# A change to a kernel

A Trainium2 kernel in Tile. Each change is traced through the code before it is run; then its result is given, and at the end why.

## The inputs

From the reference program:

~~~python
D_MODEL = 1024
BATCH = 1
SEQ = 1024
DEPTH = 1
DEC_BATCH = 8
DEC_SEQ = 1
PAST_LEN = 2048
PAGE_SIZE = 128
WINDOW = 128
ATT_BLOCK = 128
HEAD_DIM = 64
N_Q_HEADS = 8
N_KV_HEADS = 2
GQA_GROUP = N_Q_HEADS // N_KV_HEADS
ATT_WIDTH = N_Q_HEADS * HEAD_DIM
KV_WIDTH = N_KV_HEADS * HEAD_DIM
N_BUCKETS = 32
MAX_DISTANCE = WINDOW
M_HEADS = 4
M_DV = (D_MODEL // 2) // M_HEADS
M_DK = M_DV // 2
M_WIDTH = M_HEADS * M_DV
M_QK_WIDTH = M_HEADS * M_DK
MLSTM_CHUNK = 64
D_FF = -(-8 * D_MODEL // (3 * 256)) * 256
N_IN = ATT_WIDTH + 2 * KV_WIDTH + 2 * M_QK_WIDTH + 2 * M_WIDTH + 2 * M_HEADS + 2 * D_MODEL
EPS = 1e-6
NEG = -1e30
kernel_name = 'hybrid_swa_sink_mlstm_decoder_step'
_drawn_inputs = setup_inputs
def setup_inputs(seed: int = 0) -> dict:
    key = jax.random.key(seed)
    ks = jax.random.split(key, 24)
    f32 = jnp.float32
    def nrm(k, shape, scale):
        return scale * jax.random.normal(k, shape, f32)
    win_buf = min(WINDOW, PAST_LEN)
    b_if = jnp.stack([nrm(ks[9], (DEPTH, M_HEADS), 0.1),
                      jnp.linspace(3.0, 6.0, M_HEADS)[None, :] + nrm(ks[10], (DEPTH, M_HEADS), 0.1)], axis=1)
    return {
        'x_prompt': nrm(ks[0], (BATCH, SEQ, D_MODEL), 1.0),
        'x_sample': nrm(ks[1], (DEC_BATCH, DEC_SEQ, D_MODEL), 1.0),
        'cache_k_win': nrm(ks[2], (DEPTH, DEC_BATCH, win_buf, N_KV_HEADS, HEAD_DIM), 1.0),
        'cache_v_win': nrm(ks[3], (DEPTH, DEC_BATCH, win_buf, N_KV_HEADS, HEAD_DIM), 1.0),
        'state_mlstm_C': nrm(ks[4], (DEPTH, DEC_BATCH, M_HEADS, M_DV, M_DK), 0.1),
        'state_mlstm_n': nrm(ks[5], (DEPTH, DEC_BATCH, M_HEADS, M_DK), 0.1),
        'state_mlstm_m': nrm(ks[6], (DEPTH, DEC_BATCH, M_HEADS), 1.0),
        'rel_bias': nrm(ks[7], (N_BUCKETS, N_Q_HEADS), 0.1),
        'w_in': nrm(ks[8], (DEPTH, D_MODEL, N_IN), D_MODEL ** -0.5),
        'b_if': b_if,
        'sinks': nrm(ks[11], (DEPTH, N_Q_HEADS), 0.5),
        'g_attn_norm': 1.0 + nrm(ks[12], (DEPTH, D_MODEL), 0.05),
        'g_head': 1.0 + nrm(ks[13], (DEPTH, M_WIDTH), 0.05),
        'w_att_out': nrm(ks[14], (DEPTH, ATT_WIDTH, D_MODEL), ATT_WIDTH ** -0.5),
        'w_mlstm_out': nrm(ks[15], (DEPTH, M_WIDTH, D_MODEL), M_WIDTH ** -0.5),
        'w_out': nrm(ks[16], (DEPTH, D_MODEL, D_MODEL), D_MODEL ** -0.5),
        'g_ffn_norm': 1.0 + nrm(ks[17], (DEPTH, D_MODEL), 0.05),
        'w_gate': nrm(ks[18], (DEPTH, D_MODEL, D_FF), D_MODEL ** -0.5),
        'w_up': nrm(ks[19], (DEPTH, D_MODEL, D_FF), D_MODEL ** -0.5),
        'w_down': nrm(ks[20], (DEPTH, D_FF, D_MODEL), D_FF ** -0.5),
        'g_final': 1.0 + nrm(ks[21], (D_MODEL,), 0.05),
    }
def setup_inputs(seed=0):
    import zlib
    import numpy as np
    out = dict(_drawn_inputs(seed))
    spreads = {}
    factors = {'rel_bias': 7.089, 'sinks': 8.0, 'g_head': 3.493}
    for name, (base, spread) in spreads.items():
        noise = np.random.default_rng([zlib.crc32(name.encode()), seed]).standard_normal(out[name].shape)
        drawn = base * np.exp(spread * noise) if base else spread * noise
        out[name] = __import__('jax').numpy.asarray(drawn.astype(out[name].dtype))
    for name, factor in factors.items():
        out[name] = (out[name] * factor).astype(out[name].dtype)
    return out
~~~

## The kernel

This version passes the check below. Parts that the changes do not touch are left out, as marked.

~~~python
import math
from contextlib import ExitStack
import numpy as np
import concourse.bass as bass
import concourse.tile as tile
from concourse import mybir
from concourse._compat import with_exitstack
F32 = mybir.dt.float32
F32R = mybir.dt.float32r
BF16 = mybir.dt.bfloat16
AF = mybir.ActivationFunctionType
ALU = mybir.AluOpType
AX = mybir.AxisListType
PSUM = bass.MemoryType.PSUM
DRAM = bass.MemoryType.DRAM
P = 128
D = 1024
NP = 1024
NS = 8
NT = NP + NS
CW = 344
NCH = 3
KD = D // P
NB = NP // P
DFF = 2816
NEG = -1e30
EPS = 1e-6
PARTS = [5, 5, 5, 5, 2]
FIRST = 4
PER_M = 3.1
PER_A = 5.5
ET = mybir.EngineType
IN_ORDER = (ET.PE, ET.SP, ET.Pool)
C_Q, C_K, C_V, C_MQ, C_MK, C_MV, C_O, C_I, C_GA, C_GM = (
    0, 512, 640, 768, 1024, 1280, 1792, 2304, 2312, 3336)
def _bucket(dist):
    n = np.maximum(dist, 0)
    nf = np.maximum(n, 1).astype(np.float32)
    big = 16 + (np.log(nf / np.float32(16)) / np.float32(math.log(8.0)) * np.float32(16)).astype(np.int32)
    return np.where(n < 16, n, np.minimum(big, 31))
# ... lines 41 to 58 left out
def decoder_step(ctx, tc, x_prompt, x_sample, cache_k, cache_v, st_c, st_n, st_m, rel_bias, w_in, b_if, sinks,
# ... lines 60 to 63 left out
    kp = ctx.enter_context(tc.tile_pool(name="kp", bufs=1))
    up = ctx.enter_context(tc.tile_pool(name="up", bufs=20))
    hp = ctx.enter_context(tc.tile_pool(name="hp", bufs=4))
    tp = ctx.enter_context(tc.tile_pool(name="tp", bufs=11))
    wp = ctx.enter_context(tc.tile_pool(name="wp", bufs=2))
    mp = ctx.enter_context(tc.tile_pool(name="mp", bufs=2))
    pg = ctx.enter_context(tc.tile_pool(name="pg", bufs=3, space=PSUM))
    pa = ctx.enter_context(tc.tile_pool(name="pa", bufs=3, space=PSUM))
    pt = ctx.enter_context(tc.tile_pool(name="pt", bufs=2, space=PSUM))
    dp = ctx.enter_context(tc.tile_pool(name="dp", bufs=1, space=DRAM))
    def U(name, dt=F32, shape=None):
        return up.tile(shape or [P, NT], dt, tag="u", name=name)
    def T(name, shape, dt=F32):
        return tp.tile(shape, dt, tag="t", name=name)
    def S(name, shape, bufs=None):
        return mp.tile(shape, F32, tag="s_" + name, name=name, **({"bufs": bufs} if bufs else {}))
    def ps_g(name):
        return pg.tile([P, 512], F32, tag="g", name=name)
    def ps_a(name):
        return pa.tile([P, 512], F32, tag="a", name=name)
    def ps_t(name):
        return pt.tile([P, 512], F32, tag="t", name=name)
    def tt(eng, out, a, b, op):
        return eng.tensor_tensor(out=out, in0=a, in1=b, op=op)
    x_tok = [x_prompt[0, t * P:(t + 1) * P, :] for t in range(NB)] + [x_sample.rearrange("b s d -> (b s) d")]
    rows = [P] * NB + [NS]
    xs = []
    cst = kp.tile([P, 512], F32, name="cst")
    graw = kp.tile([12, P], F32, name="graw")
    ident, maskT, ones, grp4 = (cst[:, i * 128:(i + 1) * 128] for i in range(4))
    eps_t = kp.tile([P, 1], F32, name="eps_t")
    dve.memset(eps_t, EPS)
    nhalf = kp.tile([P, 4], F32, name="nhalf")
    dve.memset(nhalf, -0.5)
    warm = kp.tile([P, 1], F32, name="warm")
    act.activation(warm, eps_t, AF.Sqrt)
    gbc = U("gbc", shape=[P, D])
    act.dma_start(cst, c0)
    for t in range(NB + 1):
        xt = U(f"x{t}", shape=[P, D])
        sp.dma_start(xt[0:rows[t], :], x_tok[t])
        xs.append(xt)
        if t == 0:
            act.dma_start(gbc, g_attn[0].partition_broadcast(P))
    class Slice:
        def __init__(self, name, nk, srcs, width=P):
            self.name, self.nk, self.srcs, self.width = name, nk, srcs, width
        def view(self, t):
            return t[:, 0:self.nk * self.width].rearrange("p (k c) -> p k c", c=self.width)
        own = False
        def load(self):
            self.st = U("ws_" + self.name, shape=[P, 8 * P]) if self.own else wp.tile([P, 8 * P], F32, tag="ws", name="ws_" + self.name)
            for dst, src in self.srcs:
                sp.dma_start(dst(self.view(self.st)), src)
        def parts(self):
            if self.own:
                return [U(n + self.name, F32R, [P, 8 * P]) for n in ("wh_", "wl_")]
            return [wp.tile([P, 8 * P], F32R, tag=n, name=n + "_" + self.name) for n in ("wh", "wl")]
        def split(self):
            hi, lo = self.parts()
            n = self.nk * self.width
            m = 1 if n < 1024 else 2
            for i in range(m):
                ns = slice(i * n // m, (i + 1) * n // m)
                split(hi[:, ns], lo[:, ns], self.st[:, ns])
            self.w = self.view(hi), self.view(lo)
    whole = lambda t: t
    def wcols(w, r0, nk, c, name, width=P):
        return Slice(name, nk, [(whole, w[r0:r0 + nk * P, c:c + width].rearrange("(k p) c -> p k c", p=P))], width=width)
    def gemm(ps, w, rhs, cs, tick=None):
        n = len(rhs)
        o = ps[:, 0:cs.stop - cs.start]
# ... lines 136 to 145 left out
    def split(hi, lo, src):
        act.activation(hi, src, AF.Copy)
        tt(dve, lo, src, hi.bitcast(F32), ALU.subtract)
    wi = w_in[0]
    def head_slice(base, name):
        return wcols(wi, 0, KD, base, name)
    def q_slice(i):
        def src(kv):
            a = C_Q + kv * 256 + i * 64
            return wi[:, a:a + 64].rearrange("(k p) c -> p k c", p=P)
        return Slice(f"q{i}", KD, [(lambda t: t[:, :, 0:64], src(0)), (lambda t: t[:, :, 64:128], src(1))])
    class GateSlice(Slice):
        def __init__(self):
            Slice.__init__(self, "if", KD, [(whole, wi[:, C_I:C_I + 8].rearrange("(k p) c -> p k c", p=P))], width=8)
        def split(self):
            big, hi = self.parts()
            pool.memset(big.bitcast(F32), 0.0)
            split(hi[:, 0:64], hi[:, 64:128], self.st[:, 0:64])
            big = big.rearrange("p (k c) -> p k c", c=P)
            for q in range(4):
                dve.tensor_copy(big[:, :, 32 * q:32 * q + 4],
                                hi[:, 64 * (q // 2):64 * (q // 2) + 64].rearrange("p (k c) -> p k c", c=8)[:, :, 4 * (q % 2):4 * (q % 2) + 4].bitcast(F32))
            self.w = (big,)
    def att_slice(j):
        def src(kv):
            return w_att[0][kv * 256:kv * 256 + 256, j * P:(j + 1) * P].rearrange("(i d) c -> d i c", d=64)
        return Slice(f"wa{j}", 4, [(lambda t: t[0:64], src(0)), (lambda t: t[64:128], src(1))])
    class Side:
        def __init__(self):
            self.gens = []
        def add(self, *g):
            self.gens.extend(g)
        def step(self, n):
            while n > 0 and self.gens:
                try:
                    next(self.gens[0])
                    n -= 1
                except StopIteration:
                    self.gens.pop(0)
        def drain(self):
            self.step(1 << 30)
    side = Side()
    class Tile:
        def __init__(self, prods, evac, per=0.0, before=None, pre=None):
            self.prods, self.evac, self.per, self.before, self.pre = prods, evac, per, before, pre
    def run(tiles, jobs, tail):
        sl = [p[0] for t in tiles for p in t.prods] + tail
# ... lines 193 to 208 left out
        for n, (t, c) in enumerate(jobs):
# ... lines 210 to 217 left out
            def tick():
                acc[0] += rate
                if acc[0] >= 1.0 - 1e-9:
                    acc[0] -= 1.0
                    side.step(1)
            pss = []
            for i, (w, rhs) in enumerate(tile_.prods):
# ... lines 225 to 227 left out
                if last[t] == n and splits and not w.own:
                    splits.pop(0).split()
                    if loads:
                        loads.pop(0).load()
            tile_.evac(c, *pss)
    def call(f, *a):
        f(*a)
        yield
    hhw = [hp.tile([P, 4, NT], F32R, tag="h", name=f"hh{g}") for g in range(2)]
    hlw = [hp.tile([P, 4, NT], F32R, tag="h", name=f"hl{g}") for g in range(2)]
    h = [(hhw[k // 4][:, k % 4, :], hlw[k // 4][:, k % 4, :]) for k in range(KD)]
    tiles, jobs, tail = [], [], []
    def norm_tile(t):
        n = rows[t]
        xt = xs[t]
        ss = S("xss", [P, 1], 4)
        jk = T(f"xq{t}", [P, D], BF16)
        act.activation(jk[0:n, :], xt[0:n, :], AF.Square, accum_out=ss[0:n, :])
        act.activation(ss[0:n, :], ss[0:n, :], AF.Sqrt, bias=eps_t[0:n, :], scale=1.0 / D)
        dve.reciprocal(out=ss[0:n, :], in_=ss[0:n, :])
        dve.scalar_tensor_tensor(out=xt[0:n, :], in0=xt[0:n, :], scalar=ss[0:n, 0:1], in1=gbc[0:n, :], op0=ALU.mult, op1=ALU.mult)
        ts_ = slice(t * P, t * P + n)
        for g in range(2):
            tps = (ps_t if t % 2 else ps_a)(f"xT{t}_{g}")
            v = tps.rearrange("p (k t) -> p k t", k=4)[:, :, 0:n]
            for j in range(4):
# ... lines 254 to 257 left out
    gcol = kp.tile([P, 12], F32, name="gcol")
    def gcol_job():
        gps = ps_t("gps")
        pe.transpose(gps[:, 0:12], graw, ident[0:12, 0:12])
        dve.tensor_copy(gcol, gps[:, 0:12])
        yield
    gb = kp.tile([P, 1], F32, name="gb")
# ... lines 265 to 268 left out
    def if_evac(c, ps):
        cs = slice(c * CW, (c + 1) * CW)
        t = S("sg1", [P, CW], 2)
        act.activation(t[0:4, :], ps[64:68, 0:CW], AF.Identity, bias=gb[64:68, :])
        act.activation(t[32:36, :], ps[96:100, 0:CW], AF.Identity, bias=gb[96:100, :])
        tt(dve, igr[0:4, cs], ps[0:4, 0:CW], t[0:4, :], ALU.add)
        tt(dve, ra[32:36, cs], ps[32:36, 0:CW], t[32:36, :], ALU.add)
# ... lines 276 to 278 left out
    def gate_rows():
        q4 = slice(32, 36)
        z, e, w1, l1 = ra, rb_, rc, rd_
# ... lines 282 to 286 left out
        dve.reciprocal(out=w1[q4, :], in_=w1[q4, :])
# ... lines 288 to 297 left out
        mprev = kp.tile([4, 8], F32, name="mprev")
# ... lines 299 to 304 left out
        bme = kp.tile([4, 8], F32, name="bme")
# ... lines 306 to 314 left out
        dec = kp.tile([4, 8], F32, name="dec")
        tt(dve, dec, mprev, bme, ALU.add)
        act.activation(dec, dec, AF.Exp)
        d_bm = dp.tile([4, NP], F32, name="d_bm")
        d_dec = dp.tile([4, 8], F32, name="d_dec")
        pool.dma_start(d_bm, bm[h4, 0:NP])
        pool.dma_start(d_dec, dec)
        d_int = dp.tile([4, NP], F32, name="d_int")
        pool.dma_start(d_int, rw[64:68, 0:NP])
        decc = kp.tile([P, 2, 8], F32, name="decc")
# ... lines 325 to 328 left out
        cols = kp.tile([P, NB, 4, 4], F32, name="cols")
# ... lines 330 to 338 left out
        gs = kp.tile([NS, 8], F32, name="gs")
# ... lines 340 to 342 left out
    cst_c = [kp.tile([P, P + 1], F32, name=f"cst{j}") for j in range(2)]
    def mlstm_z(c):
        t0 = slice(c * P, (c + 1) * P)
        bmb = T(f"bmb{c}", [P, 4, P])
        pool.dma_start(bmb, rows_out[0][:, t0].partition_broadcast(P))
        kq = T(f"kq{c}", [P, 4, P])
        if c > 0:
            iv = rows_out[4].rearrange("(j u) t -> u j t", u=2)[:, :, t0]
            for u in range(2):
                pool.dma_start(kq[64 * u:64 * u + 64, 2:4, :], iv[u].unsqueeze(0).to_broadcast([64, 2, P]))
        return bmb, kq
    def mlstm_a(c, st):
        bmb, kq = st
        t0 = slice(c * P, (c + 1) * P)
# ... lines 357 to 381 left out
        return bmb, va, kq, kw, col
    def mlstm_b(c, st):
        bmb, va, kq, kw, col = st
        num = T(f"num{c}", [P, 2, 2, P + 1])
# ... lines 386 to 394 left out
        return num.rearrange("p j u v -> p (j u) v"), va, kw, col
    def mlstm_u(c, st):
        num, va, kw, col = st
        for j in range(2):
            ups = ps_a(f"mu{c}_{j}")
            for u in range(2):
                pe.matmul(ups[64 * u:64 * u + 64, 0:129], kw[:, 2 * j + u, :], va[:, 2 * j + u, :], start=True, stop=True)
            if c == 0:
                dve.tensor_copy(cst_c[j], ups[:, 0:129])
            else:
                dve.scalar_tensor_tensor(out=cst_c[j], in0=cst_c[j], scalar=rows_out[1][:, j, c:c + 1], in1=ups[:, 0:129],
                                         op0=ALU.mult, op1=ALU.add)
        return num, col
    def mlstm_c(c, st):
# ... lines 409 to 412 left out
        dve.reciprocal(out=rd, in_=rd)
        sq = S("msq", [P, 4])
        jk = mp.tile([P, P], BF16, tag="s_jk", name=f"mj{c}")
# ... lines 416 to 422 left out
        return num
    def mlstm_d(c, num):
        t0 = slice(c * P, (c + 1) * P)
        hps = ps_t(f"mh{c}")
        for hd in range(4):
            pe.transpose(hps[:, hd * P:(hd + 1) * P], num[:, hd, 0:P], ident)
        for hd in range(4):
            act.copy(hm[hd][:, t0], hps[:, hd * P:(hd + 1) * P])
    def mlstm_state_out():
        for j in range(2):
            ps = ps_t(f"co{j}")
            pe.transpose(ps[:, 0:P], cst_c[j][:, 0:P], ident)
            o = T("co", [P, P])
            act.copy(o, ps[:, 0:P])
            sp.dma_start(p_c[0, 0, 2 * j:2 * j + 2].rearrange("h v d -> v h d"), o.rearrange("p (h d) -> p h d", d=64))
            sp.dma_start(p_n[0, 0, 2 * j:2 * j + 2].rearrange("h (d o) -> (h d) o", o=1), cst_c[j][:, P:P + 1])
    def mlstm_sample():
# ... lines 440 to 447 left out
        ps2 = ps_t("sp2")
# ... lines 449 to 451 left out
        dq = dp.tile([NS, 4, 64], F32, name="dq")
        dk = dp.tile([NS, 4, 64], F32, name="dk")
        dv = dp.tile([NS, 512], F32, name="dv")
        dg = dp.tile([2, NS, 4], F32, name="dg")
# ... lines 456 to 464 left out
        v = S("sv", [P, 32], 1)
        g = S("sg", [P, 3], 1)
        rep = lambda a, m: a.unsqueeze(1).to_broadcast([32, 4, m])
        pool.dma_start(q, rep(dq.rearrange("b h d -> (b h) d"), 64))
        pool.dma_start(k, rep(dk.rearrange("b h d -> (b h) d"), 64))
        pool.dma_start(n0, rep(st_n[0].rearrange("b h d -> (b h) d"), 64))
        pool.dma_start(v, dv.rearrange("b (g v) -> (b g) v", v=32))
        for i in range(2):
            pool.dma_start(g[:, i:i + 1], rep(dg[i].rearrange("b (h o) -> (b h) o", o=1), 1))
        pool.dma_start(g[:, 2:3], rep(st_m[0].rearrange("b (h o) -> (b h) o", o=1), 1))
        yield
        cc = U("scc", shape=[P, 1024])
        cc2 = U("scc2", shape=[P, 1024])
        t1 = U("st1", shape=[P, 1024])
        cr = st_c[0].rearrange("b h (u v) d -> (b h u) (v d)", v=32)
        so = s_c[0].rearrange("b h (u v) d -> (b h u) (v d)", v=32)
        cs = [cc, cc2]
        for i in range(2):
            sp.dma_start(cs[i], cr[:, i * 1024:(i + 1) * 1024])
        w = S("sw", [P, 4], 1)
        tt(dve, w[:, 0:1], g[:, 2:3], g[:, 1:2], ALU.add)
        tt(dve, w[:, 1:2], w[:, 0:1], g[:, 0:1], ALU.max)
        sp.dma_start(s_m[0].rearrange("b (h o) -> (b h) o", o=1), w[:, 1:2].rearrange("(g u) o -> g u o", u=4)[:, 0, :])
# ... lines 488 to 497 left out
        for i in range(2):
            t3 = t1.rearrange("p (v d) -> p v d", d=64)
            c3 = cs[i].rearrange("p (v d) -> p v d", d=64)
            tt(dve, t3, v[:, 16 * i:16 * i + 16].unsqueeze(2).to_broadcast(b3), k.unsqueeze(1).to_broadcast(b3), ALU.mult)
            dve.scalar_tensor_tensor(out=cs[i], in0=cs[i], scalar=w[:, 0:1], in1=t1, op0=ALU.mult, op1=ALU.add)
            sp.dma_start(so[:, i * 1024:(i + 1) * 1024], cs[i])
            tt(dve, t3, c3, q.unsqueeze(1).to_broadcast(b3), ALU.mult)
            dve.tensor_reduce(num[:, 16 * i:16 * i + 16], t3, axis=AX.X, op=ALU.add)
        yield
        den = S("sden", [P, 2], 1)
        qn = S("sqn", [P, 64], 1)
        tt(dve, qn, n0, q, ALU.mult)
        dve.tensor_reduce(den[:, 0:1], qn, axis=AX.X, op=ALU.add)
        dve.scalar_tensor_tensor(out=den[:, 0:1], in0=den[:, 0:1], scalar=-1.0, in1=den[:, 0:1], op0=ALU.mult, op1=ALU.max)
        tt(dve, den[:, 0:1], den[:, 0:1], w[:, 3:4], ALU.max)
        dve.reciprocal(out=den[:, 0:1], in_=den[:, 0:1])
        dve.tensor_scalar(num, num, den[:, 0:1], None, op0=ALU.mult)
        act.activation(v, num, AF.Square, accum_out=den[:, 1:2])
        for _ in range(6):
            yield
        ps = ps_t("sps")
        pe.matmul(ps[:, 0:1], grp4, den[:, 1:2], start=True, stop=True)
        dve.tensor_scalar(den[:, 1:2], ps[:, 0:1], 1.0 / P, EPS, op0=ALU.mult, op1=ALU.add)
        tt(pool, den[:, 1:2], den[:, 1:2], nhalf[:, 0:1], ALU.pow)
        dve.tensor_scalar(num, num, den[:, 1:2], None, op0=ALU.mult)
        hr = T("shr", [NS, 512])
        dh = dp.tile([P, 32], F32, name="dh")
        pool.dma_start(dh, num)
        pool.dma_start(hr, dh.rearrange("(b g) v -> b (g v)", b=NS))
        for _ in range(7):
            yield
        ps4 = ps_t("sph")
        for j in range(4):
            pe.transpose(ps4[:, j * NS:(j + 1) * NS], hr[:, j * P:(j + 1) * P], ident[0:NS, 0:NS])
        for j in range(4):
            act.copy(hm[j][:, sc], ps4[:, j * NS:(j + 1) * NS])
    qT = [U(f"q{i}") for i in range(4)]
    kT = U("kT")
    vT = U("vT")
    biasp = [U(f"bias{kv}", shape=[P, 4, 256]) for kv in range(2)]
    sink = kp.tile([P, 8], F32, name="sink")
    nsink = kp.tile([P, 8], F32, name="nsink")
    sinks_s = kp.tile([64, 1], F32, name="sinks_s")
    bias_s = kp.tile([64, P], F32, name="bias_s")
    def bias_tables():
        oh = U("oh", shape=[P, 640])
        pool.dma_start(oh, c1)
        yield
        rb = kp.tile([33, 8], F32, name="rb")
        pool.memset(rb[32:33, :], 1.0)
        pool.dma_start(rb[0:32, :], rel_bias)
        yield
        yield
        rb8 = kp.tile([32, 8, 8], F32, name="rb8")
        dve.tensor_copy(rb8, rb[0:32, :].unsqueeze(1).to_broadcast([32, 8, 8]))
        pool.dma_start(sink, sinks[0].partition_broadcast(P))
        dve.tensor_scalar(nsink, sink, -1.0, None, op0=ALU.mult)
        for b in range(NS):
            pool.dma_start(sinks_s[8 * b:8 * b + 8, :], sinks[0].rearrange("(h o) -> h o", o=1))
        ps = ps_t("bt")
        pe.matmul(ps[0:8, 0:384], rb, oh[0:33, 0:384], start=True, stop=True)
        trow = T("trow", [8, 384])
        dve.tensor_copy(trow, ps[0:8, 0:384])
        d_t = dp.tile([8, 384], F32, name="d_t")
        pool.dma_start(d_t, trow)
        for _ in range(5):
            yield
        for kv in range(2):
            for g in range(2):
                br_ = T(f"brev{kv}{g}", [P, 2, 256])
                for u in range(2):
                    r = d_t[4 * kv + 2 * g + u, :]
                    pool.dma_start(br_[:, u, :], bass.AP(r.tensor, r.offset, [[1, P], [1, 256]]))
                psr = ps_t(f"br{kv}{g}")
                pe.matmul(psr, oh[:, 512:640], br_.rearrange("p u k -> p (u k)"), start=True, stop=True)
                act.copy(biasp[kv][:, 2 * g:2 * g + 2, :], psr.rearrange("p (u k) -> p u k", k=256))
                yield
        ps2 = ps_t("bts")
        pe.matmul(ps2[0:64, 0:P], rb8.rearrange("p b h -> p (b h)"), oh[0:32, 384:512], start=True, stop=True)
        dve.tensor_copy(bias_s, ps2[0:64, 0:P])
    yat = qT
    vtok = U("vtok", shape=[P, NB, P])
    def v_tokens():
        for g in range(2):
            ps = ps_t(f"vt{g}")
            for j in range(4):
                b = 4 * g + j
                pe.transpose(ps[:, j * P:(j + 1) * P], vT[:, b * P:(b + 1) * P], ident)
            act.copy(vtok[:, 4 * g:4 * g + 4, :], ps.rearrange("p (b d) -> p b d", d=P))
        sp.dma_start(p_vw[0, 0].rearrange("t k d -> t (k d)"), vtok[:, NB - 1, :])
        ps = ps_t("kt")
        pe.transpose(ps[:, 0:P], kT[:, NP - P:NP], ident)
        o = T("co", [P, P])
        act.copy(o, ps[:, 0:P])
        sp.dma_start(p_kw[0, 0].rearrange("t k d -> t (k d)"), o)
    def attn_a(i, bp):
        prs = [T(f"ap{i}_{bp}_{kv}", [P, 2, 256]) for kv in range(2)]
        pr = lambda n, nk: prs[n // 2][:, n % 2, 0:nk]
# ... lines 596 to 620 left out
        dve.reciprocal(out=sm, in_=sm)
# ... lines 622 to 624 left out
        return prs, nks
    def attn_c(i, bp, st):
        prs, nks = st
        pTs = []
# ... lines 629 to 643 left out
        return pTs, nks
    def attn_d(i, bp, st):
        pTs, nks = st
        yps = ps_a(f"ay{i}_{bp}")
        for u in range(2):
            b, nkb = 2 * bp + u, nks[u] // P
            for kb in range(nkb):
                for kv in range(2):
                    o = 64 * kv
                    c = (2 * kv + kb) * P
                    pe.matmul(yps[o:o + 64, u * P:(u + 1) * P], vtok[:, b + 1 - nkb + kb, o:o + 64], pTs[u][:, c:c + P],
                              start=(kb == 0), stop=(kb == nkb - 1))
        act.copy(yat[i][:, 2 * bp * P:(2 * bp + 2) * P], yps[:, 0:256])
    def skewed(units, stages, offs):
        st = {}
        for t in range(len(units) + offs[-1]):
            for o, f in zip(offs, stages):
                if 0 <= t - o < len(units):
                    u = units[t - o]
                    st[u] = f(*u) if o == 0 else f(*u, st[u])
                    yield
    def among(main, sub, every):
        n = 0
        for _ in main:
            n += 1
            if n % every == 0:
                next(sub, None)
            yield
        yield from sub
    def attn_sample():
# ... lines 674 to 678 left out
        ps = ps_t("snew")
# ... lines 680 to 685 left out
        for dst, src, o in ((s_kw, cache_k, 0), (s_vw, cache_v, P)):
            pool.dma_start(dst[0, :, 0:P - 1], src[0, :, 1:P])
            pool.dma_start(dst[0, :, P - 1].rearrange("b k d -> b (k d)"), new[:, o:o + P])
        yield
        kst = U("kst", shape=[P, NS, P])
        for g in range(2):
            ps = ps_t(f"kst{g}")
            for j in range(4):
                pe.transpose(ps[:, j * P:(j + 1) * P], ks[:, 4 * g + j, :], ident)
            act.copy(kst[:, 4 * g:4 * g + 4, :], ps.rearrange("p (b d) -> p b d", d=P))
        qb = S("qb", [P, NS, 8], 1)
        pool.memset(qb, 0.0)
        for i in range(4):
            dve.tensor_copy(qb[0:64, :, i], qT[i][0:64, sc])
            dve.tensor_copy(qb[64:128, :, 4 + i], qT[i][64:128, sc])
        yield
        ps = ps_t("ssT")
        for b in range(NS):
            pe.matmul(ps[:, 8 * b:8 * b + 8], kst[:, b, :], qb[:, b, :], start=True, stop=True)
        sT = S("sT", [P, 64], 1)
        act.copy(sT, ps[:, 0:64])
        ps = ps_t("ss")
        pe.transpose(ps[0:64, 0:P], sT, ident)
        pr = S("spr", [64, P], 1)
        c = S("sc4", [64, 4], 1)
        dve.tensor_tensor_reduce(out=pr, in0=ps[0:64, 0:P], in1=bias_s, scale=1.0, scalar=NEG, op0=ALU.add, op1=ALU.max,
                                 accum_out=c[:, 0:1])
        tt(dve, c[:, 0:1], c[:, 0:1], sinks_s, ALU.max)
        tt(dve, c[:, 2:3], sinks_s, c[:, 0:1], ALU.subtract)
        dve.tensor_scalar(c[:, 0:1], c[:, 0:1], -1.0, None, op0=ALU.mult)
        act.activation(pr, pr, AF.Exp, bias=c[:, 0:1], accum_out=c[:, 1:2])
        act.activation(c[:, 2:3], c[:, 2:3], AF.Exp)
        tt(dve, c[:, 1:2], c[:, 1:2], c[:, 2:3], ALU.add)
        dve.reciprocal(out=c[:, 1:2], in_=c[:, 1:2])
        dve.tensor_scalar(pr, pr, c[:, 1:2], None, op0=ALU.mult)
        yield
        ps = ps_t("spt")
        pe.transpose(ps[:, 0:64], pr, ident[0:64, 0:64])
        pT = S("spT", [P, 64], 1)
        act.copy(pT, ps[:, 0:64])
        yield
        ps = ps_t("spv")
        for b in range(NS):
            pe.matmul(ps[:, 8 * b:8 * b + 8], vs[:, b, :], pT[:, 8 * b:8 * b + 8], start=True, stop=True)
        pv = ps[:, 0:64].rearrange("p (b h) -> p h b", h=8)
        for i in range(4):
            dve.tensor_copy(yat[i][0:64, sc], pv[0:64, i, :])
            dve.tensor_copy(yat[i][64:128, sc], pv[64:128, 4 + i, :])
    def w1(base, name):
        return wcols(wi, 0, KD, base, name)
    def plain(sl, dst, scale, per, before=None):
        def evac(c, ps):
            act.activation(dst[:, c * CW:(c + 1) * CW], ps[:, 0:CW], AF.Copy, scale=scale)
        tiles.append(Tile([(sl, h)], evac, per, before))
    rows_out = []
    def rows_job():
        g = gate_rows()
        next(g)
        for _ in range(8):
            yield
        rows_out.extend(next(g))
        yield
    side.add(*[call(norm_tile, t) for t in range(3, NB + 1)])
    tiles.append(Tile([(GateSlice(), h)], if_evac, 1))
    plain(w1(C_MQ, "mq0"), mq[0], 1.0, 1)
    plain(w1(C_MQ + P, "mq1"), mq[1], 1.0, 1)
    plain(w1(C_MK, "mk0"), mk[0], 0.125, 1)
    plain(w1(C_MK + P, "mk1"), mk[1], 0.125, 1.5, lambda: side.add(gcol_job(), rows_job(), bias_tables()))
    for j in range(4):
        plain(w1(C_MV + j * P, f"mv{j}"), mv[j], 1.0, 1)
    plain(w1(C_K, "k"), kT, 1.0, PER_M, lambda: side.add(skewed([(c,) for c in range(NB)], [mlstm_z, mlstm_a, mlstm_b, mlstm_u, mlstm_c, mlstm_d], [0, 1, 2, 2, 3, 4]),
                                                    call(mlstm_state_out)))
    plain(w1(C_V, "v"), vT, 1.0, PER_M)
    for i in range(4):
        plain(q_slice(i), qT[i], 0.125, PER_M)
    def sigmoid_exp(dst, ps):
        act.activation(dst, ps, AF.Exp, scale=-1.0)
        dve.tensor_scalar(dst, dst, 1.0, None, op0=ALU.add)
        dve.reciprocal(out=dst, in_=dst)
    def attn_start():
        side.drain()
        ms = mlstm_sample()
        next(ms)
        v_tokens()
        main = skewed([(i, bp) for i in range(4) for bp in range(4)], [attn_a, attn_c, attn_d], [0, 2, 3])
        side.add(among(among(main, ms, 1), attn_sample(), 6))
    sgs = kp.tile([P, 4, NS], F32, name="sgs")
    def o_tile(j):
        def evac(c, ps):
            a = c * CW
            n = min(CW, NP - a)
            sg = S("sg1", [P, CW], 2)
            sigmoid_exp(sg, ps[:, 0:CW])
            dve.scalar_tensor_tensor(out=hm[j][:, a:a + n], in0=hm[j][:, a:a + n], scalar=gcol[:, 8 + j:9 + j], in1=sg[:, 0:n], op0=ALU.mult, op1=ALU.mult)
            if n < CW:
                dve.tensor_copy(sgs[:, j, :], sg[:, n:CW])
        return Tile([(w1(C_O + j * P, f"o{j}"), h)], evac, PER_A, attn_start if j == 0 else None)
    tiles.extend(o_tile(j) for j in range(4))
    ym, ya, mixm, mixed = [], [], [None] * KD, []
    def pair_split(dst, src):
        def pre(c):
            if c == 0:
                dst.extend((U(f"{src[0].name[:2]}h{j}", F32R), U(f"{src[0].name[:2]}l{j}", F32R)) for j in range(4))
            cs = slice(c * CW, (c + 1) * CW)
            for j in range(4):
                split(dst[j][0][:, cs], dst[j][1][:, cs], src[j][:, cs])
        return pre
    def gm_tile(j):
        def before():
            mixm[j] = U(f"mixm{j}")
            if j == 0:
                side.drain()
                for i in range(4):
                    dve.scalar_tensor_tensor(out=hm[i][:, NP:NT], in0=hm[i][:, NP:NT], scalar=gcol[:, 8 + i:9 + i], in1=sgs[:, i, :],
                                             op0=ALU.mult, op1=ALU.mult)
        def evac(c, ps, ps2):
            cs = slice(c * CW, (c + 1) * CW)
            sg = S("sg1", [P, CW], 2)
            act.activation(sg, ps[:, 0:CW], AF.Sigmoid)
            tt(dve, mixm[j][:, cs], ps2[:, 0:CW], sg, ALU.mult)
        return Tile([(w1(C_GM + j * P, f"gm{j}"), h), (wcols(w_ml[0], 0, 4, j * P, f"wm{j}"), ym)], evac, 0, before, pair_split(ym, hm) if j == 0 else None)
    tiles.extend(gm_tile(j) for j in range(KD))
    def mix_split(j, c):
        cs = slice(c * CW, (c + 1) * CW)
        split(mixed[j][0][:, cs], mixed[j][1][:, cs], mixm[j][:, cs])
    def ga_tile(j):
        def before():
            if j == KD - 1:
                xr_load(0)
        def evac(c, ps, ps2):
            cs = slice(c * CW, (c + 1) * CW)
            sg = S("sg1", [P, CW], 2)
            act.activation(sg, ps[:, 0:CW], AF.Sigmoid)
            tt(dve, sg, ps2[:, 0:CW], sg, ALU.mult)
            tt(dve, mixm[j][:, cs], mixm[j][:, cs], sg, ALU.add)
        return Tile([(w1(C_GA + j * P, f"ga{j}"), h), (att_slice(j), ya)], evac, 0, before, pair_split(ya, yat) if j == 0 else None)
# ... lines 822 to 824 left out
    def xr_load(half):
        for t in range(NB + 1):
            xr[t] = T(f"xr{t}_{half}", [P, 512])
            sp.dma_start(xr[t][0:rows[t], :], x_tok[t][:, half * 512:(half + 1) * 512])
# ... lines 829 to 845 left out
    rr = [None]
    ssq = [None]
    def ffn_split(j, c):
        cs = slice(c * CW, (c + 1) * CW)
        g = gcol[:, j:j + 1]
        act.activation(f[j][0][:, cs], x1[j][:, cs], AF.Copy, scale=g)
        dve.scalar_tensor_tensor(out=f[j][1][:, cs], in0=x1[j][:, cs], scalar=g, in1=f[j][0][:, cs].bitcast(F32),
                                 op0=ALU.mult, op1=ALU.subtract)
    def wo_start():
        g = [[hp.tile([P, 4, NT], F32R, tag="h", name=f"m{n}{i}") for i in range(2)] for n in "hl"]
        mixed.extend((g[0][k // 4][:, k % 4, :], g[1][k // 4][:, k % 4, :]) for k in range(KD))
        side.add(residual())
    def wo_tile(j):
        def before():
            if j == 0:
                wo_start()
                ssq[0] = U("ssq")
        def evac(c, ps):
            cs = slice(c * CW, (c + 1) * CW)
            tt(dve, x1[j][:, cs], ps[:, 0:CW], x1[j][:, cs], ALU.add)
            if j == 0:
                act.activation(ssq[0][:, cs], x1[j][:, cs], AF.Square)
            else:
                sg = S("sg1", [P, CW], 2)
                act.activation(sg, x1[j][:, cs], AF.Square)
                tt(dve, ssq[0][:, cs], ssq[0][:, cs], sg, ALU.add)
        def pre(c):
            for k in range(KD):
                mix_split(k, c)
            if c == 0:
                side.step(1)
        return Tile([(wcols(w_out[0], 0, KD, j * P, f"wo{j}"), mixed)], evac, 0.8, before, pre if j == 0 else None)
    tiles.extend(wo_tile(j) for j in range(KD))
    def ffn_start():
        side.drain()
        g = [[hp.tile([P, 4, NT], F32R, tag="h", name=f"f{n}{i}") for i in range(2)] for n in "hl"]
        f.extend((g[0][k // 4][:, k % 4, :], g[1][k // 4][:, k % 4, :]) for k in range(KD))
    def rr_job(c):
        if c == 0:
            rr[0] = U("rr")
        cs = slice(c * CW, (c + 1) * CW)
        ps = ps_t(f"rr{c}")
        pe.matmul(ps[:, 0:CW], ones, ssq[0][:, cs], start=True, stop=True)
        act.activation(rr[0][:, cs], ps[:, 0:CW], AF.Sqrt, bias=eps_t, scale=1.0 / D)
        dve.reciprocal(out=rr[0][:, cs], in_=rr[0][:, cs])
    def up_tile(m, ac):
        def before():
            if m == 0:
                ffn_start()
                rr_job(0)
                rr_job(1)
                side.add(call(rr_job, 2))
            ac.append((U(f"ah{m}", F32R), U(f"al{m}", F32R)))
        def pre(c):
            for j in range(KD):
                ffn_split(j, c)
        def evac(c, ps, ps2):
            ah, al = ac[-1]
            cs = slice(c * CW, (c + 1) * CW)
            z = S("sg1", [P, CW], 2)
            tt(dve, z, ps[:, 0:CW], rr[0][:, cs], ALU.mult)
            act.activation(z, z, AF.Silu)
            u = S("sg2", [P, CW], 2)
            tt(dve, u, ps2[:, 0:CW], rr[0][:, cs], ALU.mult)
            tt(dve, u, u, z, ALU.mult)
            split(ah[:, cs], al[:, cs], u)
        return Tile([(wcols(w_gate[0], 0, KD, m * P, f"wg{m}"), f), (wcols(w_up[0], 0, KD, m * P, f"wu{m}"), f)], evac, 1, before, pre if m == 0 else None)
    def down_tile(m0, nm, j, ac):
        def evac(c, ps):
            cs = slice(c * CW, (c + 1) * CW)
            tt(dve, x1[j][:, cs], ps[:, 0:CW], x1[j][:, cs], ALU.add)
        return Tile([(wcols(w_down[0], m0 * P, nm, j * P, f"wd{m0}_{j}"), ac)], evac)
    m0 = 0
    for nm in PARTS:
# ... lines 920 to 933 left out
    def finish(t):
        n = rows[t]
        ot = U(f"yo{t}", shape=[P, D])
        ss = S("fss", [P, 3], 3)
        pss = []
        for g in range(2):
            ps = (ps_t if t % 2 else ps_a)(f"yt{t}_{g}")
            for j in range(4):
                k = 4 * g + j
                pe.transpose(ps[0:n, j * P:(j + 1) * P], x1[k][:, t * P:t * P + n], ident)
            act.activation(ot[0:n, g * 512:(g + 1) * 512], ps[0:n, :], AF.Square, accum_out=ss[0:n, g:g + 1])
            pss.append(ps)
            if g == 0:
                yield
        tt(dve, ss[0:n, 2:3], ss[0:n, 0:1], ss[0:n, 1:2], ALU.add)
        act.activation(ss[0:n, 2:3], ss[0:n, 2:3], AF.Sqrt, bias=eps_t[0:n, :], scale=1.0 / D)
        dve.reciprocal(out=ss[0:n, 2:3], in_=ss[0:n, 2:3])
        for g in range(2):
            gs = slice(g * 512, (g + 1) * 512)
            dve.scalar_tensor_tensor(out=ot[0:n, gs], in0=pss[g][0:n, :], scalar=ss[0:n, 2:3], in1=gf[0:n, gs],
                                     op0=ALU.mult, op1=ALU.mult)
        (sp if t % 2 == 0 else act).dma_start(y_tok[t], ot[0:n, :])
# ... lines 956 to 972 left out
    for i in nc.cur_bb.bb.instructions:
        if i.engine in IN_ORDER:
            if i.engine in order:
                tc.add_manual_dep(i, order[i.engine].name, mybir.DependencyInfo(mybir.DependencyClass.NoSync, mybir.DependencyReason.DATA),
                                  reason="program order")
            order[i.engine] = i
_INS = ['x_prompt', 'x_sample', 'cache_k_win', 'cache_v_win', 'state_mlstm_C', 'state_mlstm_n', 'state_mlstm_m',
        'rel_bias', 'w_in', 'b_if', 'sinks', 'g_attn_norm', 'g_head', 'w_att_out', 'w_mlstm_out', 'w_out',
        'g_ffn_norm', 'w_gate', 'w_up', 'w_down', 'g_final', 'c0', 'c1']
_OUTS = [((1, 1024, 1024), 'float32'), ((8, 1, 1024), 'float32'),
# ... lines 983 to 986 left out
def kernel(**inputs):
# ... lines 988 to 996 left out
    for name in _INS:
        a = _np.ascontiguousarray(inputs[name])
        arrays[f"in_{name}_dram"] = a
        args.append(nc.dram_tensor(f"in_{name}_dram", a.shape, _mybir.dt.from_np(a.dtype), kind="ExternalInput").ap())
    for i, (shape, dtype) in enumerate(_OUTS):
        dt = _mybir.dt.from_np(_np.dtype(dtype))
        args.append(nc.dram_tensor(f"out_{i}_dram", shape, dt, kind="ExternalOutput").ap())
# ... lines 1004 to 1008 left out
~~~

## The check

Each version is built for the chip and then run in the instruction-level simulator with its race detector on. The run must end, and the outputs must be finite and agree with the reference within bounds. A version can fail by a data race, a semaphore race, a deadlock, NaN or inf, wrong values, a read of memory that it has not written, or a refusal by the build. The simulator fills memory that was never written with NaN and refuses most reads of bytes that still belong to an earlier tile. Tile gives a tile its slot at its first write; tiles of one tag take their slots in the order in which the code first writes them, while other ready work may be reordered; a deadlock over slots is found when the kernel is built.

## Change 1, to the kernel above

~~~diff
--- before.py
+++ after.py
@@ -27,8 +27,9 @@
 EPS = 1e-6
 PARTS = [5, 5, 5, 5, 2]
 FIRST = 4
-PER_M = 3.1
-PER_A = 5.5
+PER_M = 4.3
+WARM = 24
+PER_A = 3.0
 ET = mybir.EngineType
 IN_ORDER = (ET.PE, ET.SP, ET.Pool)
 C_Q, C_K, C_V, C_MQ, C_MK, C_MV, C_O, C_I, C_GA, C_GM = (
@@ -91,12 +92,16 @@
     cst = kp.tile([P, 512], F32, name="cst")
     graw = kp.tile([12, P], F32, name="graw")
     ident, maskT, ones, grp4 = (cst[:, i * 128:(i + 1) * 128] for i in range(4))
-    eps_t = kp.tile([P, 1], F32, name="eps_t")
-    dve.memset(eps_t, EPS)
     nhalf = kp.tile([P, 4], F32, name="nhalf")
     dve.memset(nhalf, -0.5)
     warm = kp.tile([P, 1], F32, name="warm")
-    act.activation(warm, eps_t, AF.Sqrt)
+    dve.memset(warm, 0.0)
+    act.activation(warm, warm, AF.Exp)
+    wz = kp.tile([P, 512], BF16, name="wz")
+    dve.memset(wz, 0.0)
+    wps = ps_g("warm")
+    for _ in range(WARM):
+        pe.matmul(wps, wz[:, 0:P], wz, start=True, stop=True)
     gbc = U("gbc", shape=[P, D])
     act.dma_start(cst, c0)
     for t in range(NB + 1):
@@ -233,6 +238,9 @@
     def call(f, *a):
         f(*a)
         yield
+    def rstd(v):
+        dve.tensor_scalar(v, v, 1.0 / D, EPS, op0=ALU.mult, op1=ALU.add)
+        tt(pool, v, v, nhalf[0:v.shape[0], 0:v.shape[1]], ALU.pow)
     hhw = [hp.tile([P, 4, NT], F32R, tag="h", name=f"hh{g}") for g in range(2)]
     hlw = [hp.tile([P, 4, NT], F32R, tag="h", name=f"hl{g}") for g in range(2)]
     h = [(hhw[k // 4][:, k % 4, :], hlw[k // 4][:, k % 4, :]) for k in range(KD)]
@@ -243,8 +251,7 @@
         ss = S("xss", [P, 1], 4)
         jk = T(f"xq{t}", [P, D], BF16)
         act.activation(jk[0:n, :], xt[0:n, :], AF.Square, accum_out=ss[0:n, :])
-        act.activation(ss[0:n, :], ss[0:n, :], AF.Sqrt, bias=eps_t[0:n, :], scale=1.0 / D)
-        dve.reciprocal(out=ss[0:n, :], in_=ss[0:n, :])
+        rstd(ss[0:n, :])
         dve.scalar_tensor_tensor(out=xt[0:n, :], in0=xt[0:n, :], scalar=ss[0:n, 0:1], in1=gbc[0:n, :], op0=ALU.mult, op1=ALU.mult)
         ts_ = slice(t * P, t * P + n)
         for g in range(2):
@@ -465,14 +472,15 @@
         v = S("sv", [P, 32], 1)
         g = S("sg", [P, 3], 1)
         rep = lambda a, m: a.unsqueeze(1).to_broadcast([32, 4, m])
-        pool.dma_start(q, rep(dq.rearrange("b h d -> (b h) d"), 64))
-        pool.dma_start(k, rep(dk.rearrange("b h d -> (b h) d"), 64))
         pool.dma_start(n0, rep(st_n[0].rearrange("b h d -> (b h) d"), 64))
-        pool.dma_start(v, dv.rearrange("b (g v) -> (b g) v", v=32))
+        pool.dma_start(g[:, 2:3], rep(st_m[0].rearrange("b (h o) -> (b h) o", o=1), 1))
+        yield
         for i in range(2):
             pool.dma_start(g[:, i:i + 1], rep(dg[i].rearrange("b (h o) -> (b h) o", o=1), 1))
-        pool.dma_start(g[:, 2:3], rep(st_m[0].rearrange("b (h o) -> (b h) o", o=1), 1))
-        yield
+        pool.dma_start(k, rep(dk.rearrange("b h d -> (b h) d"), 64))
+        yield
+        pool.dma_start(q, rep(dq.rearrange("b h d -> (b h) d"), 64))
+        pool.dma_start(v, dv.rearrange("b (g v) -> (b g) v", v=32))
         cc = U("scc", shape=[P, 1024])
         cc2 = U("scc2", shape=[P, 1024])
         t1 = U("st1", shape=[P, 1024])
@@ -481,6 +489,8 @@
         cs = [cc, cc2]
         for i in range(2):
             sp.dma_start(cs[i], cr[:, i * 1024:(i + 1) * 1024])
+        for _ in range(3):
+            yield
         w = S("sw", [P, 4], 1)
         tt(dve, w[:, 0:1], g[:, 2:3], g[:, 1:2], ALU.add)
         tt(dve, w[:, 1:2], w[:, 0:1], g[:, 0:1], ALU.max)
@@ -501,9 +511,10 @@
             tt(dve, t3, v[:, 16 * i:16 * i + 16].unsqueeze(2).to_broadcast(b3), k.unsqueeze(1).to_broadcast(b3), ALU.mult)
             dve.scalar_tensor_tensor(out=cs[i], in0=cs[i], scalar=w[:, 0:1], in1=t1, op0=ALU.mult, op1=ALU.add)
             sp.dma_start(so[:, i * 1024:(i + 1) * 1024], cs[i])
+            yield
             tt(dve, t3, c3, q.unsqueeze(1).to_broadcast(b3), ALU.mult)
             dve.tensor_reduce(num[:, 16 * i:16 * i + 16], t3, axis=AX.X, op=ALU.add)
-        yield
+            yield
         den = S("sden", [P, 2], 1)
         qn = S("sqn", [P, 64], 1)
         tt(dve, qn, n0, q, ALU.mult)
@@ -513,7 +524,7 @@
         dve.reciprocal(out=den[:, 0:1], in_=den[:, 0:1])
         dve.tensor_scalar(num, num, den[:, 0:1], None, op0=ALU.mult)
         act.activation(v, num, AF.Square, accum_out=den[:, 1:2])
-        for _ in range(6):
+        for _ in range(2):
             yield
         ps = ps_t("sps")
         pe.matmul(ps[:, 0:1], grp4, den[:, 1:2], start=True, stop=True)
@@ -524,7 +535,7 @@
         dh = dp.tile([P, 32], F32, name="dh")
         pool.dma_start(dh, num)
         pool.dma_start(hr, dh.rearrange("(b g) v -> b (g v)", b=NS))
-        for _ in range(7):
+        for _ in range(4):
             yield
         ps4 = ps_t("sph")
         for j in range(4):
@@ -686,7 +697,8 @@
         for dst, src, o in ((s_kw, cache_k, 0), (s_vw, cache_v, P)):
             pool.dma_start(dst[0, :, 0:P - 1], src[0, :, 1:P])
             pool.dma_start(dst[0, :, P - 1].rearrange("b k d -> b (k d)"), new[:, o:o + P])
-        yield
+        for _ in range(6):
+            yield
         kst = U("kst", shape=[P, NS, P])
         for g in range(2):
             ps = ps_t(f"kst{g}")
@@ -699,11 +711,13 @@
             dve.tensor_copy(qb[0:64, :, i], qT[i][0:64, sc])
             dve.tensor_copy(qb[64:128, :, 4 + i], qT[i][64:128, sc])
         yield
+        yield
         ps = ps_t("ssT")
         for b in range(NS):
             pe.matmul(ps[:, 8 * b:8 * b + 8], kst[:, b, :], qb[:, b, :], start=True, stop=True)
         sT = S("sT", [P, 64], 1)
         act.copy(sT, ps[:, 0:64])
+        yield
         ps = ps_t("ss")
         pe.transpose(ps[0:64, 0:P], sT, ident)
         pr = S("spr", [64, P], 1)
@@ -718,11 +732,13 @@
         tt(dve, c[:, 1:2], c[:, 1:2], c[:, 2:3], ALU.add)
         dve.reciprocal(out=c[:, 1:2], in_=c[:, 1:2])
         dve.tensor_scalar(pr, pr, c[:, 1:2], None, op0=ALU.mult)
-        yield
+        for _ in range(3):
+            yield
         ps = ps_t("spt")
         pe.transpose(ps[:, 0:64], pr, ident[0:64, 0:64])
         pT = S("spT", [P, 64], 1)
         act.copy(pT, ps[:, 0:64])
+        yield
         yield
         ps = ps_t("spv")
         for b in range(NS):
@@ -753,22 +769,22 @@
     plain(w1(C_MK + P, "mk1"), mk[1], 0.125, 1.5, lambda: side.add(gcol_job(), rows_job(), bias_tables()))
     for j in range(4):
         plain(w1(C_MV + j * P, f"mv{j}"), mv[j], 1.0, 1)
-    plain(w1(C_K, "k"), kT, 1.0, PER_M, lambda: side.add(skewed([(c,) for c in range(NB)], [mlstm_z, mlstm_a, mlstm_b, mlstm_u, mlstm_c, mlstm_d], [0, 1, 2, 2, 3, 4]),
-                                                    call(mlstm_state_out)))
+    def mlstm_start():
+        main = skewed([(c,) for c in range(NB)], [mlstm_z, mlstm_a, mlstm_b, mlstm_u, mlstm_c, mlstm_d], [0, 1, 2, 2, 3, 4])
+        side.add(among(main, mlstm_sample(), 2), call(mlstm_state_out))
+    def attn_start():
+        side.drain()
+        v_tokens()
+        main = skewed([(i, bp) for i in range(4) for bp in range(4)], [attn_a, attn_c, attn_d], [0, 2, 3])
+        side.add(among(main, attn_sample(), 2))
+    plain(w1(C_K, "k"), kT, 1.0, PER_M, mlstm_start)
     plain(w1(C_V, "v"), vT, 1.0, PER_M)
     for i in range(4):
-        plain(q_slice(i), qT[i], 0.125, PER_M)
+        plain(q_slice(i), qT[i], 0.125, PER_M if i < 2 else PER_A, attn_start if i == 2 else None)
     def sigmoid_exp(dst, ps):
         act.activation(dst, ps, AF.Exp, scale=-1.0)
         dve.tensor_scalar(dst, dst, 1.0, None, op0=ALU.add)
         dve.reciprocal(out=dst, in_=dst)
-    def attn_start():
-        side.drain()
-        ms = mlstm_sample()
-        next(ms)
-        v_tokens()
-        main = skewed([(i, bp) for i in range(4) for bp in range(4)], [attn_a, attn_c, attn_d], [0, 2, 3])
-        side.add(among(among(main, ms, 1), attn_sample(), 6))
     sgs = kp.tile([P, 4, NS], F32, name="sgs")
     def o_tile(j):
         def evac(c, ps):
@@ -779,7 +795,7 @@
             dve.scalar_tensor_tensor(out=hm[j][:, a:a + n], in0=hm[j][:, a:a + n], scalar=gcol[:, 8 + j:9 + j], in1=sg[:, 0:n], op0=ALU.mult, op1=ALU.mult)
             if n < CW:
                 dve.tensor_copy(sgs[:, j, :], sg[:, n:CW])
-        return Tile([(w1(C_O + j * P, f"o{j}"), h)], evac, PER_A, attn_start if j == 0 else None)
+        return Tile([(w1(C_O + j * P, f"o{j}"), h)], evac, PER_A)
     tiles.extend(o_tile(j) for j in range(4))
     ym, ya, mixm, mixed = [], [], [None] * KD, []
     def pair_split(dst, src):
@@ -883,18 +899,31 @@
     def rr_job(c):
         if c == 0:
             rr[0] = U("rr")
-        cs = slice(c * CW, (c + 1) * CW)
-        ps = ps_t(f"rr{c}")
-        pe.matmul(ps[:, 0:CW], ones, ssq[0][:, cs], start=True, stop=True)
-        act.activation(rr[0][:, cs], ps[:, 0:CW], AF.Sqrt, bias=eps_t, scale=1.0 / D)
-        dve.reciprocal(out=rr[0][:, cs], in_=rr[0][:, cs])
+        a = c * CW
+        blocks = [(a + o, min(P, CW - o)) for o in range(0, CW, P)]
+        ps = ps_t(f"rs{c}")
+        r = S("rrs", [P, 3], 3)
+        for i, (o, n) in enumerate(blocks):
+            pe.matmul(ps[0:n, i:i + 1], ssq[0][:, o:o + n], ones[:, 0:1], start=True, stop=True)
+        m = len(blocks) - 1
+        n = blocks[m][1]
+        for sl, q in ((slice(0, m), P), (slice(m, m + 1), n)):
+            dve.tensor_scalar(r[0:q, sl], ps[0:q, sl], 1.0 / D, EPS, op0=ALU.mult, op1=ALU.add)
+            tt(pool, r[0:q, sl], r[0:q, sl], nhalf[0:q, 0:sl.stop - sl.start], ALU.pow)
+        yield
+        ps2 = ps_t(f"rr{c}")
+        dg = T(f"dg{c}", [P, CW])
+        for i, (o, n) in enumerate(blocks):
+            q = slice(i * P, i * P + n)
+            dve.tensor_scalar(dg[0:n, q], ident[0:n, 0:n], r[0:n, i:i + 1], None, op0=ALU.mult)
+            pe.matmul(ps2[:, q], ones[0:n, :], dg[0:n, q], start=True, stop=True)
+        act.copy(rr[0][:, a:a + CW], ps2[:, 0:CW])
+        yield
     def up_tile(m, ac):
         def before():
             if m == 0:
                 ffn_start()
-                rr_job(0)
-                rr_job(1)
-                side.add(call(rr_job, 2))
+                side.add(*[rr_job(c) for c in range(NCH)])
             ac.append((U(f"ah{m}", F32R), U(f"al{m}", F32R)))
         def pre(c):
             for j in range(KD):
@@ -909,7 +938,7 @@
             tt(dve, u, ps2[:, 0:CW], rr[0][:, cs], ALU.mult)
             tt(dve, u, u, z, ALU.mult)
             split(ah[:, cs], al[:, cs], u)
-        return Tile([(wcols(w_gate[0], 0, KD, m * P, f"wg{m}"), f), (wcols(w_up[0], 0, KD, m * P, f"wu{m}"), f)], evac, 1, before, pre if m == 0 else None)
+        return Tile([(wcols(w_gate[0], 0, KD, m * P, f"wg{m}"), f), (wcols(w_up[0], 0, KD, m * P, f"wu{m}"), f)], evac, 3 if m == 0 else 1, before, pre if m == 0 else None)
     def down_tile(m0, nm, j, ac):
         def evac(c, ps):
             cs = slice(c * CW, (c + 1) * CW)
@@ -946,8 +975,7 @@
             if g == 0:
                 yield
         tt(dve, ss[0:n, 2:3], ss[0:n, 0:1], ss[0:n, 1:2], ALU.add)
-        act.activation(ss[0:n, 2:3], ss[0:n, 2:3], AF.Sqrt, bias=eps_t[0:n, :], scale=1.0 / D)
-        dve.reciprocal(out=ss[0:n, 2:3], in_=ss[0:n, 2:3])
+        rstd(ss[0:n, 2:3])
         for g in range(2):
             gs = slice(g * 512, (g + 1) * 512)
             dve.scalar_tensor_tensor(out=ot[0:n, gs], in0=pss[g][0:n, :], scalar=ss[0:n, 2:3], in1=gf[0:n, gs],
~~~

### Trace

1. The hunks, in the diff's order.
- Constants: `PER_M` 3.1 to 4.3, `PER_A` 5.5 to 3.0, `WARM = 24`.
- Start: `eps_t` goes. `warm` is zeroed and passed through Exp. `wz` (BF16, 1024 bytes a partition) feeds 24 matmuls into one PSUM tile of tag `g`.
- `rstd`: a DVE scale and add, then a Pool `pow` against `nhalf`. It is used in `norm_tile` and `finish`.
- `mlstm_sample`: DMAs into `q`, `k`, `g`, `v` are regrouped, and yields move.
- `attn_sample`: more yields, six of them before `kst` and `qb`.
- `mlstm_start`: the sample generator joins the mLSTM pipeline, one step in two.
- `attn_start` moves from the first `o` tile to tile `q2`. `among` gets `every` = 2.
- `rr_job`: a two-step generator with new tile `rrs` [P,3] and T tile `dg` [P,344]. All three jobs become side work, with `per` 3 on tile m = 0.

2. Warm-up. Does each operand have a writer? `dve.memset(wz, 0.0)` covers all 512 columns and `dve.memset(warm, 0.0)` precedes the Exp. The output [128,512] in fp32 is 2048 bytes, one bank. Each matmul has `start=True`, and nobody reads `wps`. TensorE writes only PSUM here. The slot returns after the last matmul. Closed.

3. `eps_t`. The printed users were `warm`, `norm_tile`, `rr_job` and `finish`, and all four are rewritten. Hidden bodies such as `mlstm_c` cannot be searched.

4. `rstd`. For t = 0, v is [128,1] and `nhalf[0:128, 0:1]` matches. For t = 8, n = 8 and both operands are [8,1]. In `finish`, v is `ss[0:n, 2:3]` and the first memset filled `nhalf` with -0.5. Pool reads and writes SBUF only, so the ban on Pool touching PSUM is kept. (v/1024 + 1e-6)^-0.5 equals the old square root followed by reciprocal.

5. `rr_job`, indices. CW = 344 gives blocks of 128, 128 and 88 columns, so m = 2 and n = 88. Matmuls fill `ps[0:128,0]`, `ps[0:128,1]` and `ps[0:88,2]`. The DVE then reads [0:128,0:2] and [0:88,2:3], exactly what was written. The Trainium skill's page on PSUM says that `first_mm` clears bits over the bank and leaves data, so columns 0 and 1 survive the third matmul. Pool sees only `r` and `nhalf`, in SBUF. In the second half, the diagonal [n,n] against `ones[0:n,:]` broadcasts each value over 128 partitions. Columns 0 to 343 of `ps2` are all written before `act.copy`.

6. `rr_job`, time. Does `evac` of m = 0 find `rr[0]` written? `ffn_start` drains the side list first. Taking `per` as steps per job, three steps in c = 0 run both halves of job 0 and the first half of job 1. The next three finish jobs 1 and 2. Each column range is copied before its `evac`. How ticks are spread inside `gemm` is left out, but the count suffices.

7. mLSTM sample work. At the `k` tile, `mq`, `mk`, `mv` and the rows job are traced already, the latter being queued ahead. Each of `k`, `g`, `q`, `v` is filled before its printed arithmetic. `t1`, `cs` and `num` keep their handles over the new yields. `hm[j][:, sc]` is written before `attn_start` drains, hence before the `o` tiles and the sample-column scaling in `gm_tile`.

8. Slots in that phase. `scc`, `scc2` and `st1` now want tag `u` beside `mq`, `mk`, `mv`, `kT`, `vT`, two bias tiles and q0, q1: 4 + 4 + 2 + 2 + 2 + 3 = 17 of 20, plus `hm` and whatever the hidden row tiles hold. `shr` takes a T slot while the chunk pipeline is full. The allocations of `mlstm_a` are left out, so neither total can be formed and no cycle is shown.

9. Attention main against q2 and q3. With `PER_A` = 3.0, the jobs q2 c = 0..2 cover steps 1 to 9 and q3 c = 0..2 cover steps 10 to 18. The skewed pipeline takes 1, 1, 2, then 3 steps per t, so t = 0..7 uses 1 + 1 + 2 + 15 = 19. `attn_a(2,0)` is therefore step 20 and `attn_a(3,0)` step 32. The q2 evacuation ends after step 9 and the q3 evacuation after step 18. The main readers are behind their writers.

10. Does `attn_sample` keep the same distance? Its copy loop reads every query tile: `for i in range(4): dve.tensor_copy(qb[0:64, :, i], qT[i][0:64, sc])`. `sc` is the sample range, columns 1024 to 1031, which only the c = 2 evacuation (columns 688 to 1031) writes. For qT[3] that is traced after step 18. With `every` = 2, call number k of `next(sub)` falls on main step 2k. Call 1 goes to the first of the six new yields, calls 2 to 6 pass them, and call 7 runs `kst` and `qb`: step 14, inside q3 c = 1.

11. Can hidden yields rescue it? Lines 674 to 678 and 680 to 685 are partly left out. One yield there moves the read to step 16 and two to step 18, both ahead of the last evacuation. Three would move it to step 20, behind it. The printed lines give step 14.

12. Does Tile's ordering close it? A dependency follows traced order. A read traced before its write gets no wait on that write; the write is made to wait for the read instead. qT[3] has its slot from an earlier write at c = 0 but no data in columns 1024 to 1031, so those bytes are unwritten or still another tile's. The old code was protected because `attn_start` sat on `o_tile(0)`, after all query tiles.

13. `yat = qT`: `attn_d(0, bp)` overwrites only columns below 1024, and the sample writes to `yat` come several calls after `qb`. No second fault there.

14. Weighing. The arithmetic rewrites close. The slot totals of step 8 stay open but unsupported. The early read of qT[3]'s sample columns follows from the printed counts and depends only on fewer than three hidden yields. The forecast is a refused read of memory not yet written for that tile, with a pass still quite possible if the hidden yields delay the copy.

Verdict before the run: it reads memory that it has not written, or goes out of bounds (chance of passing: 45 in 100).

### Result

The version read memory that it had not written, or went out of bounds.

~~~text
RuntimeError: Attempt to read data for sbuf tensor q3_172 (id: 50) accessed memory that's potentially conflicting with
  - mv0_159 (line 76, id: 37)
~~~

## Trying a fix

Steps 10 and 12 found it: `q3_172` is index 3 of `qT`, and its unwritten sample columns still belong to `mv0_159`. The copies into `qb` must be traced after main step 18; twelve yields put them at step 26 or later.

~~~diff
--- before.py
+++ after.py
@@ -698,5 +698,5 @@
             pool.dma_start(dst[0, :, 0:P - 1], src[0, :, 1:P])
             pool.dma_start(dst[0, :, P - 1].rearrange("b k d -> b (k d)"), new[:, o:o + P])
-        for _ in range(6):
+        for _ in range(12):
             yield
         kst = U("kst", shape=[P, NS, P])
~~~

With twelve yields the `qb` copies fall on call 13, main step 26, eight steps behind the last `q3` evacuation; hidden yields only add distance. Call 20 ends the printed stages, within the 24 calls of 48 main steps, and `gm_tile` drains any rest. The sample cache tiles live longer, but the built version already held them into the steady pipeline, so a slot deadlock is unlikely. A fault later in the run, in the `rr_job` rewrite for instance, may have been hidden. Chance of passing: 85 in 100.

The patched version passed the check.

The run confirms that delaying `kst`, `qb` and the later sample work cures the fault; the patched version was not run on a chip. It gives up the early start of the sample attention from `kst` on, and the order still rests on step counts. Step 18 takes `per` as steps per job; some of the lines of `run` and `gemm` that turn it into steps are left out. The forecast's "Call 20 ends the printed stages" is false: call 20 stops at the last printed yield and call 21 runs `spv`, still within 24. No run tested the `rr_job` rewrite alone.

## Why change 1 failed

The deciding rule is step 12's, which comes from the code's traced order: a read traced before its write gets no wait on that write. Before change 1, `attn_start` at `o_tile(0)` placed every query evacuation ahead of the copies. The patch moves no main attention step, so those copies, here of `qT[3]`, the fourth query tile, were the reader. A chip (not run) would follow the failing order too and take old values for sample queries.

The trace in hindsight. Steps 10 and 12 decided it, and they hold. Step 11 rested on left-out lines: up to two hidden yields still fail (step 18), three would reach step 20. The failure fits at most two. The simulator was reached, so the slot totals left open in step 8 produced no deadlock found by the build. Of step 12's alternatives, the message settles on another tile's bytes. The patched version passed, so no second fault showed behind the first.

To carry over. When side work is started earlier, its rate is changed or its yields are recounted, compare the step of each read, the last column range included, with the evacuation that writes it; check the helper generator apart from the main one, because it may read all tiles at once.
